# A change to a kernel

A Trainium2 kernel in raw Bass. Each change is traced through the code before it is run; then its result is given, and at the end why.

## The inputs

From the reference program:

~~~python
D_MODEL = 1024
BATCH = 1
SEQ = 256
DEPTH = 2
GRID_W = 64
CTX_LEN = 256
EPS = 1e-6
F32 = jnp.float32
MLA_HEADS = 4
MLA_Q_RANK = 256
MLA_KV_RANK = 128
MLA_NOPE = 64
MLA_ROPE = 32
MLA_V = 64
MLA_QK = MLA_NOPE + MLA_ROPE
Q_BLOCK = 128
ROPE_BASE = 10000.0
HG_HEADS = 4
HG_DK = 64
HG_DV = 64
ML_HEADS = 4
ML_DK = 64
ML_DV = 64
RT_HEADS = 4
RT_DK = 64
RT_DV = 64
CHUNK = 64
N_BRANCH = 4
BRANCH_W = 256
D_FF = 4 * D_MODEL
IN_SIZES = (
    MLA_Q_RANK, MLA_KV_RANK, MLA_ROPE,
    HG_HEADS * HG_DK, HG_HEADS * HG_DV, HG_HEADS * HG_DK, HG_HEADS * HG_DK, HG_HEADS * HG_DV,
    ML_HEADS * ML_DK, ML_HEADS * ML_DK, ML_HEADS * ML_DV, ML_HEADS * ML_DV, 4 * ML_HEADS,
    RT_HEADS * RT_DK, RT_HEADS * RT_DK, RT_HEADS * RT_DV, RT_HEADS * RT_DV,
    N_BRANCH * D_MODEL,
)
IN_WIDTH = sum(IN_SIZES)
kernel_name = 'hybrid_mla_hgrn2_mlstm_retention_dit'
~~~

The reference program's inputs, by name, type and shape:

~~~text
x: float32 [1, 256, 1024]
c: float32 [1, 1024]
ctx: float32 [1, 256, 1024]
c_ctx: float32 [1024]
w_mod: float32 [2, 1024, 6144]
b_mod: float32 [2, 6144]
norm1_g: float32 [2, 1024]
norm2_g: float32 [2, 1024]
w_in: float32 [2, 1024, 7856]
mla_qa_g: float32 [2, 256]
mla_kva_g: float32 [2, 128]
w_uq: float32 [2, 256, 384]
w_ukv: float32 [2, 128, 512]
mla_qn_g: float32 [2, 96]
mla_kn_g: float32 [2, 96]
hg_lb_raw: float32 [2, 256]
hg_norm_g: float32 [2, 64]
ml_gate_b: float32 [2, 16]
ml_norm_g: float32 [2, 64]
rt_decay_logit: float32 [2, 2, 4]
rt_norm_g: float32 [2, 64]
w_branch: float32 [2, 4, 256, 1024]
w_out: float32 [2, 1024, 1024]
w_ff1: float32 [2, 1024, 4096]
w_ff2: float32 [2, 4096, 1024]
~~~

## The kernel

This version passes the check below. Parts that the changes do not touch are left out, as marked.

~~~python
from contextlib import ExitStack
import concourse.bass as bass
from concourse import mybir
ALU = mybir.AluOpType
ACT = mybir.ActivationFunctionType
F32 = mybir.dt.float32
F32R = mybir.dt.float32r
BF16 = mybir.dt.bfloat16
U16 = mybir.dt.uint16
AX_X = mybir.AxisListType.X
P = 128
D = 1024
# ... lines 13 to 18 stand in the diff
HD = 64
QK = 96
# ... lines 21 to 24 left out
SLOTS = 3
SLOT = KD * 256 + 2 * 256
# ... lines 27 to 33 left out
MLA, HG, ML, RT = range(4)
# ... lines 35 to 40 left out
class Signal:
    def __init__(self, sem, reached):
        self.sem, self.reached, self.count, self.events = sem, reached, 0, {}
    def up(self, event):
        self.count += 1
        self.events[event] = self.count
        return self.sem, 1
    def at(self, event):
        return self.sem, self.reached.get(event, 1)
# ... lines 50 to 66 left out
FIRST_TILES = [(name, j) for name in ("hff", "hfb") for j in range(2)]
# ... lines 68 to 79 left out
def part_key(l, part):
    return (part[0], l) + part[1:]
# ... lines 82 to 91 left out
def next_part(part):
    return PARTED[PARTED.index(part) + 1]
def ff_block(l, f):
    half, i = divmod(f, 2 * KD)
    return ("ff1", l, KD * half + i) if i < KD else ("ff2", l, i - KD, half)
# ... lines 97 to 133 left out
def build(nc, io, reached):
    with ExitStack() as ctx:
        def sb(name, cols, dt=F32):
            return ctx.enter_context(nc.sbuf_tensor(name, [P, cols], dt))
        signals = {}
# ... lines 139 to 145 stand in the diff
        par = sb("par", 2 * NPAR)
        SQ = sb("SQ", 2 * T)[:, :].rearrange("p (a t) -> p a t", a=2)
        RS = sb("RS", 2 * T)[:, :].rearrange("p (a t) -> p a t", a=2)
        SG = sb("SG", 3 * T)[:, :].rearrange("p (a t) -> p a t", a=3)
        zero4 = sb("zero4", 4)[:, :]
        aroot = sb("aroot", 8 + 32)
# ... lines 152 to 155 left out
        cs = sb("cs", KD * 2)
        wide = sb("wide", KD * 46)[:, :].rearrange("p (k c) -> p k c", k=KD)
        KROPE = sb("krope", T)[:, :]
        modt = sb("modt", 2 * 96)
        coef = sb("coef", 2 * 32)
        lbt = sb("lbt", 16)
# ... lines 162 to 176 stand in the diff
        def unit(i, n=1):
            return arena[:, i * T:(i + n) * T]
        crow_mixer = unit(38, 4).rearrange("p (s k) -> p s k", s=2)
# ... lines 180 to 183 left out
        def tab(name, rows=P):
            a, b = TF[name]
            return tf[0:rows, a:b]
# ... lines 187 to 198 left out
            return unit(4 * i, 4).rearrange("p (k c) -> p k c", k=KD)
# ... lines 200 to 206 stand in the diff
        H_HI, H_LO = [part(i, KD).rearrange("p (k t) -> p k t", k=KD) for i in (52, 12)]
        W_PARTS = [(part(60, 4), part(8, 4)), (part(0, 4), part(4, 4))]
# ... lines 209 to 220 stand in the diff
        XR = unit(0, KD).rearrange("p (k t) -> p k t", k=KD)
# ... lines 222 to 229 left out
        OUT_HI = {n: part(20 + i, 2).rearrange("p (j t) -> p j t", j=2) for n, i in OUT_HIGH.items()}
        OUT_LO = {n: part(8 + 2 * (n % 2), 2).rearrange("p (j t) -> p j t", j=2) for n in OUT_HIGH}
# ... lines 232 to 238 stand in the diff
        FT = unit(8, 4).rearrange("p (h t) -> p h t", h=HEADS)
# ... lines 240 to 287 left out
        product = signal("product")
# ... lines 289 to 308 left out
        s_sum = signal("squares_summed")
# ... lines 310 to 333 left out
        s_mh = signal("mixer_high")
# ... lines 335 to 344 left out
        place = {key: n for n, key in enumerate(plan)}
# ... lines 346 to 381 left out
        for n, key in enumerate(plan):
            slot_count[n % SLOTS] += 16 * len(sources(key))
            ready.append(slot_count[n % SLOTS])
        def weights(pe, key, cols=None):
# ... lines 386 to 404 left out
        def _(pe):
            turn = [0]
            holder = {}
            def bank(name, fixed=None):
# ... lines 409 to 411 left out
                if before is not None and frees:
                    sig, event = frees[before]
                    pe.wait_ge(*signals[sig].at(event))
# ... lines 415 to 423 left out
            def split(l, part):
                kind, c = part[0], 256
                if kind == "in":
                    a, b = IN_COLS[part[1]]
                    c = b - a
                return [w[:, 0:KD * c].rearrange("p (k c) -> p k c", k=KD) for w in (high_of(part), low_of(l, part))]
            def parted(key, l, part, j, x_hi, x_lo, n, first=None, m=P, fixed=None):
                w_hi, w_lo = split(l, part)
                ps = bank(key, fixed)
                c = slice(j * P, j * P + m)
                for k in range(KD):
                    if j == 0 and k % 4 == 0:
                        pe.wait_ge(*s_ml.at(("w", l, part, k // 4)))
                    if first:
                        pe.wait_ge(*s_ml.at((first, l, k)))
                    pe.matmul(ps[0:m, 0:n], w_hi[:, k, c], x_hi[:, k, 0:n], start=(k == 0), stop=False)
                    pe.matmul(ps[0:m, 0:n], w_hi[:, k, c], x_lo[:, k, 0:n], start=False, stop=False)
                    last = pe.matmul(ps[0:m, 0:n], w_lo[:, k, c], x_hi[:, k, 0:n], start=False, stop=(k == KD - 1))
                last.then_inc(*product.up(key))
            def value_step(l, name, j, k, ps):
                w_hi, w_lo = split(l, ("in", name))
# ... lines 445 to 453 stand in the diff
                nt = T if l == 0 else LAT
                key = (name, l, j)
                new_last[("in", l, name)] = key
                if name in VALUES:
                    ps = bank(key)
# ... lines 459 to 474 stand in the diff
                ps = bank(("mg", l, 0))
                for i in range(4):
                    last = pe.matmul(ps[:, i * 16:(i + 1) * 16], SG[64:96, 0, i * P:(i + 1) * P], tab("sel16")[64:96],
# ... lines 478 to 490 left out
            def condition_rows():
                for q in range(4):
                    ps = bank(("crow", q), fixed=q - ROTATING)
                    pe.wait_ge(*s_sil.at("row"))
                    pe.matmul(ps[:, :], ones_row, crow_row[:, q * T:(q + 1) * T], start=True, stop=True)\
                        .then_inc(*product.up(("crow", q)))
# ... lines 497 to 505 left out
            def first_rows(i):
                if i == 0:
                    pe.wait_ge(*s_sil.at("wide"))
                ps = bank(("mrow", i), fixed=-2 + i % 2)
                for x in range(2):
                    pe.wait_ge(s_first[2 * i + x].sem, 16)
                    last = modulate_rows(ps, first_block(2 * i + x), x, x == 0, x == 1)
                last.then_inc(*product.up(("mrow", i)))
# ... lines 514 to 520 left out
            def first_products(l):
                tiles = [(bank((name, l, j)), name, j) for name, j in FIRST_TILES]
                if l == 0:
                    first_columns(0)
                    warm(4)
                for k in range(KD):
# ... lines 527 to 543 stand in the diff
                    if pair:
                        first_columns(pair)
            def norm_sum(l, w):
# ... lines 547 to 556 stand in the diff
                pe.wait_ge(*s_sum.at(("sum", l, w, KD - 2)))
                for s, a, ps in sums:
                    pe.matmul(ps[:, 0:LAT], tab("ones"), ACC[:, 0, a], start=True, stop=False)
                for s, a, ps in sums:
                    pe.wait_ge(*s_sq.at(("sq", l, w, KD - 1, s)))
                    pe.matmul(ps[:, 0:LAT], tab("ones"), ACC[:, KD - 1, a], start=False, stop=True)\
                        .then_inc(*product.up(("ss", l, w, s)))
                busy(("norm", l, w), 5)
            def spread(key, columns, nt, m=P):
                ps = bank(key)
                for s in range(nt):
                    last = pe.matmul(ps[0:m, s * P:(s + 1) * P], columns[:, s:s + 1].broadcast_to([P, m]),
                                     tab("ident"), start=True, stop=True)
                last.then_inc(*product.up(key))
# ... lines 571 to 577 stand in the diff
                last_round = 1 if l == 0 else 0
                for m in ms:
                    j, i = divmod(m, 2)
                    slot = weights(pe, ("gate", l, n, j))
                    wb = slot[:, 2048:2560].rearrange("p (k c) -> p k c", k=2)
                    if (n, m) not in ahead:
                        gate(l, n, m)
                    if n in OUT_HIGH:
                        branch_parted(l, n, j, i, nt)
                    else:
                        if m == 0:
                            pe.wait_ge(*s_og.at(("og", n, l, last_round)))
                        dense(("br", l, n, m), wb, i * P, OUT[:, n % 2], 2, nt)
                    if i:
                        new_last[("gate", l, n, j)] = ("br", l, n, m)
            def branch_parted(l, n, j, i, nt):
                w_hi, w_lo = branch_high(n, j), branch_low(l, n, j)
# ... lines 595 to 861 left out
            def mla_heads(l):
# ... lines 863 to 872 left out
                for s in range(nq):
                    for j in range(2):
# ... lines 875 to 884 stand in the diff
                    dense(("aq", l, b), w, b * P, AQL, 2, nt)
# ... lines 886 to 954 left out
            def ff_multiply(l, f):
# ... lines 956 to 958 left out
                w_hi, w_lo = [w.rearrange("p (k c) -> p k c", k=kt) for w in ff_parts(l, f)]
# ... lines 960 to 973 left out
            def ff_first(l):
                nt = T if l == 0 else LAT
                tiles = [(f, j, bank(ff_product(l, f, j))) for f in range(2) for j in range(2)]
                for k in range(KD):
                    pe.wait_ge(*s_h.at(("h", l, 1, k)))
                    for f, j, ps in tiles:
                        w_hi, w_lo = [w.rearrange("p (k c) -> p k c", k=KD)[:, k, j * P:(j + 1) * P] for w in ff_parts(l, f)]
# ... lines 981 to 985 left out
                    for f, j, ps in tiles:
                        w_hi = ff_parts(l, f)[0].rearrange("p (k c) -> p k c", k=KD)[:, k, j * P:(j + 1) * P]
# ... lines 988 to 993 left out
            for l in range(DEPTH):
# ... lines 995 to 1056 left out
                gate(l, MLA, AHEAD[l] - 1)
# ... lines 1058 to 1064 stand in the diff
                ff_first(l)
                for f in range(1, FF_STEPS):
# ... lines 1067 to 1069 left out
        def _(sp):
            def load(n):
# ... lines 1072 to 1080 left out
                for a, b, src in sources(key):
                    sp.dma_start(ring[:, base + a:base + b], src).then_inc(loaded[n % SLOTS].sem, 16)
            sp.dma_start(csv, io["c"]).then_inc(s_cond.sem, 16)
            sp.dma_start(crow_row, io["c_rows"][0:1]).then_inc(s_crow_mixer.sem, 16)
            for i in range(2):
                sp.dma_start(X[:, 4 * i:4 * i + 4], io["x"][:, 4 * i:4 * i + 4]).then_inc(s_input[i].sem, 16)
            def load_first(i):
                for x in range(2):
                    a = (i + FIRST * x) * 2048
# ... lines 1090 to 1099 stand in the diff
                _, _, src = sources(plan[i])[0]
                sp.dma_start(ring[:, i * SLOT + 1024:i * SLOT + 2048], src[:, 1024:2048]).then_inc(loaded[i].sem, 16)
            load_first(3)
# ... lines 1103 to 1110 left out
            for n in range(3, len(plan)):
# ... lines 1112 to 1124 left out
                if plan[n] == ff_block(0, 2):
                    sp.wait_ge(*product.at(("wo", 0, KD - 1)))
                    sp.dma_start(crow, io["c_rows"]).then_inc(s_crow.sem, 16)
                if plan[n] == ("in", 1, "hq"):
                    for i, ks in enumerate((slice(0, 6), slice(6, KD))):
                        sp.wait_ge(*s_x.at(("x", 0, 1, ks.stop - 1)))
                        sp.dma_start(io["spill"][:, ks], X[:, ks, 0:LAT]).then_inc(s_spill[i].sem, 16)
# ... lines 1132 to 1145 left out
            for ks in (slice(0, 4), slice(4, 7), slice(7, KD)):
                sp.wait_ge(*s_x.at(("x", DEPTH - 1, 1, ks.stop - 1)))
                sp.dma_start(io["out"][:, ks], X[:, ks, 0:LAT]).then_inc(s_out.sem, 16)
            sp.wait_ge(s_out.sem, 3 * 16)
        @block.scalar
        def _(act):
            def square(l, w, k):
# ... lines 1153 to 1155 left out
                if l > 0 or w > 0:
                    x = (l if w else l - 1, 0 if w else 1, k)
                    if k == KD - 1:
                        for s in range(n // LAT):
                            a = slice(s * LAT, (s + 1) * LAT)
                            act.wait_ge(*s_x.at(("x", *x) if (s + 1) * LAT == n else ("first", *x)))
# ... lines 1162 to 1167 left out
            def norm(l, w):
# ... lines 1169 to 1183 left out
                for s in range(1 if l == 0 and w == 0 else n // LAT):
                    ps = read(act, ("ss", l, w, s))
                    freed(("ss", l, w, s), "squares", ("ln", l, w, s))
                    a = slice(0, n) if l == 0 and w == 0 else slice(s * LAT, (s + 1) * LAT)
                    r = RS[:, 0, a]
                    act.activation(r, ps[:, 0:a.stop - a.start], ACT.Ln, bias=tab("eps")).then_inc(*s_sq.up(("ln", l, w, s)))
                    act.wait_ge(*s_sq.at(("ln", l, w, s)))
# ... lines 1191 to 1199 stand in the diff
                            act.wait_ge(*s_nrm.at(("first", l, w)))
# ... lines 1201 to 1203 left out
                        b = inner(l) if l and w else a
                        last = act.activation(high[:, k, b], raw[:, k, a], ACT.Identity, bias=shift[:, k, s:s + 1])
# ... lines 1206 to 1212 left out
            def first_high(x):
                for i, name in enumerate(("hff", "hfb")):
# ... lines 1215 to 1217 left out
                    act.activation(high_of(("in", name))[:, c], ring[:, i * SLOT:i * SLOT + 2048][:, c], ACT.Copy)\
                        .then_inc(*s_mh.up(("w", 0, ("in", name), x)))
            def first_rows(i):
                ps = read(act, ("mrow", i))
                freed(("mrow", i), "modulation_rows", ("row", i))
                if i >= 2:
                    act.wait_ge(*product.at(("mcol", i - 2)))
                act.activation(SQ[:, 0, 256 * (i % 2):256 * (i % 2) + 256], ps[:, 0:256], ACT.Copy)\
                    .then_inc(*s_row.up(("row", i)))
            def condition_rows():
                act.wait_ge(s_crow.sem, 16)
                act.activation(crow, crow, ACT.Silu).then_inc(*s_sil.up("rows"))
# ... lines 1230 to 1232 left out
            def part_high(l, part):
# ... lines 1234 to 1238 left out
                raw = weights(act, part_key(l, part))
# ... lines 1240 to 1242 left out
                for x in range(2):
                    act.activation(hi[:, h * x:h * (x + 1)], raw[:, h * x:h * (x + 1)], ACT.Copy)\
                        .then_inc(*s_mh.up(("w", l, part, x)))
                if part[0] == "gate" and part[1] in OUT_HIGH:
# ... lines 1247 to 1249 left out
                    act.activation(branch_high(n, j), raw[:, 2048:2560].rearrange("p (k c) -> p k c", k=2), ACT.Copy)\
                        .then_inc(*s_mh.up(("branch", l, n, j)))
            def out_high(n, l):
                nt = T if l == 0 else LAT
                for j in range(2):
                    act.wait_ge(*s_og.at(("og", n, l, j)))
                    act.activation(OUT_HI[n][:, j, 0:nt], OUT[:, n % 2, j, 0:nt], ACT.Copy).then_inc(*s_mh.up(("out", l, n, j)))
# ... lines 1257 to 1265 left out
            def gate_high(l):
                raw = weights(act, ("in", l, "mo"))[:, 2048:2048 + KD * 48]
                act.activation(MG_W[:, :, 64:80], raw[:, 0:KD * 16].rearrange("p (k c) -> p k c", k=KD), ACT.Copy)
                act.activation(MG_W[:, :, 0:32], raw[:, KD * 16:KD * 48].rearrange("p (k c) -> p k c", k=KD), ACT.Copy)\
                    .then_inc(*s_mh.up(("mg", l)))
            def gate_rows(l):
                ps = read(act, ("mgp", l))
                freed(("mgp", l), "projected_scalar", ("mgc", l))
                act.activation(SG[0:96, 0, :], ps[0:96, :], ACT.Copy).then_inc(*s_pa.up(("mgc", l)))
            def rope_rows(l):
                ps = read(act, ("krope", l))
                freed(("krope", l), "mla_scalar", ("krope", l))
                act.activation(KROPE, ps[:, :], ACT.Copy).then_inc(*s_aa.up(("krope", l)))
            def merged_high(l, ks):
# ... lines 1280 to 1286 stand in the diff
                elif f > 2:
                    act.wait_ge(*product.at(ff_product(l, f - 4 if f == 4 else f - 2)))
                raw = weights(act, ff_block(l, f))
                for x in range(2):
                    a = slice(1024 * x, 1024 * (x + 1))
                    act.activation(ff_parts(l, f)[0][:, a], raw[:, a], ACT.Copy).then_inc(*s_whi.up((l, f, x)))
            def hidden(l, m):
# ... lines 1294 to 1303 left out
                act.activation(HID_HI[:, m % 16, inner(l)], r, ACT.Square).then_inc(*s_f1.up(("high", l, m)))
# ... lines 1305 to 1341 left out
            def hgrn_cross(l):
                n = T if l == 0 else LAT
                for j in range(2):
                    for d in range(2):
# ... lines 1346 to 1349 left out
                        act.activation(o, i, ACT.Copy).then_inc(*s_hx.up(("x128", l, j, d)))
# ... lines 1351 to 1353 left out
                for h in range(HEADS):
                    ps = read(act, ("h256", l, h))
                    freed(("h256", l, h), "hgrn_cross", ("x256", l, h))
                    act.activation(XP2[:, h, :], ps[:, :], ACT.Copy).then_inc(*s_hx.up(("x256", l, h)))
            def branch_features(n, l):
# ... lines 1359 to 1367 left out
                for j in range(2):
                    ps = read(act, ("os", n, l, j))
                    freed(("os", n, l, j), "branch_raw", ("oln", n, l, j))
                    act.activation(RS[:, j, 0:nt], ps[:, 0:nt], ACT.Ln, bias=tab("eps")).then_inc(*s_oa.up(("oln", n, l, j)))
                for j in range(2):
                    act.wait_ge(*s_oa.at(("oln", n, l, j)))
                    act.activation(RS[:, j, 0:nt], RS[:, j, 0:nt], ACT.Exp, scale=-0.5).then_inc(*s_oa.up(("ort", n, l, j)))
            def branch_tokens(l):
                rounds = range(2 if l == 0 else 1)
                act.wait_ge(*s_lp.at(("add", l, HEADS - 1)))
# ... lines 1378 to 1381 left out
                for g in rounds:
# ... lines 1383 to 1389 stand in the diff
                freed(("gt", l, n, m), "merge_gate", ("sg", l, n, m))
                i = MERGES.index((l, n, m))
                if i >= 3:
                    before = MERGES[i - 3]
                    act.wait_ge(*(s_mv.at(("mp", *before)) if before[1] == HG else s_ma.at(("acc", *before))))
                act.activation(SG[:, i % 3, 0:nt], ps[:, 0:nt], ACT.Tanh, scale=0.5).then_inc(*s_sg.up(("sg", l, n, m)))
            def merge(l, n, ms=range(KD), ahead=()):
                for m in ms:
                    if m % 2 == 0:
                        part_high(l, next_part(("gate", n, m // 2)))
                    if m not in ahead:
                        gate(l, n, m)
                    if n == MLA and m >= 2:
                        merged_high(l, [m - 2])
            def log_sigmoid_parts(a, b, src):
                act.activation(a, src, ACT.Abs).then_inc(*s_la.up(("ls", "abs", act_step[0])))
                act.wait_ge(*s_la.at(("ls", "abs", act_step[0])))
                act.activation(a, a, ACT.Exp, scale=-1.0).then_inc(*s_la.up(("ls", "exp", act_step[0])))
# ... lines 1408 to 1424 left out
            def mlstm(l):
# ... lines 1426 to 1429 left out
                act.activation(EMT[:, 0:nt // P, :], ps[:, 0:nt // 2].rearrange("p (s g) -> p s g", g=64), ACT.Exp,
                               scale=-1.0).then_inc(*s_la.up(("em", l)))
# ... lines 1432 to 1442 left out
            def retention_decay(l, h):
                if h == 0:
                    act.wait_ge(s_rtab.sem, 16 * (l + 1))
                    act.wait_ge(*s_rv.at(("lgam", l)))
                for d, (far, e) in enumerate(((RADF, RD[h]), (RADB, RDB))):
                    if h and d:
                        act.wait_ge(*s_rp.at(("d", l, h - 1)))
                    act.activation(e, far, ACT.Exp, scale=lgam(l, d, h)).then_inc(*s_ra.up(("e", l, h, d)))
# ... lines 1451 to 1533 left out
            for l in range(DEPTH):
# ... lines 1535 to 1577 left out
                mlstm(l)
                part_high(l, ("in", "ql"))
# ... lines 1580 to 1585 stand in the diff
                branch_features(RT, l)
                gate(l, RT, 0)
# ... lines 1588 to 1603 left out
                for j in range(2):
                    ps = read(act, ("rb", l, j))
                    freed(("rb", l, j), "branch_raw", ("rb", l, j))
                    act.activation(RS[:, j, 0:nt], ps[:, 0:nt], ACT.Copy).then_inc(*s_oa.up(("rb", l, j)))
# ... lines 1608 to 1614 left out
                for f in range(FF_STEPS):
                    first = ff_block(l, f)[0] == "ff1"
# ... lines 1617 to 1628 left out
        def _(dve):
            def norm(l, w):
                n = T if (w == 0 or l == 0) else LAT
                if l == 0 and w == 0:
                    for k in range(1, KD, 2):
# ... lines 1634 to 1653 stand in the diff
                            part_low(l, ("in", "hff"), [1])
                            part_low(l, ("in", "hfb"), [1])
                        first_modulation(k // 2)
                    for s in range(n // LAT):
# ... lines 1658 to 1660 left out
                        if k == 0 and s:
                            last.then_inc(*s_nrm.up(("first", l, w)))
                        last = dve.scalar_tensor_tensor(out=raw[:, k, a], in0=X[:, k, a], scalar=coefv[:, l, w, k, s:s + 1],
                                                        in1=RS[:, 0, a], op0=ALU.mult, op1=ALU.mult)
                    last.then_inc(*s_nrm.up(("n", l, w, k)))
                    if k % 2 or (k and (l or w)):
                        input_low(l, w, k - 1)
# ... lines 1668 to 1674 stand in the diff
                for s in range(n // LAT):
                    a = slice(s * LAT, (s + 1) * LAT)
                    b = inner(l) if l and w else a
                    last = dve.scalar_tensor_tensor(out=low[:, k, b], in0=raw[:, k, a],
                                                    scalar=modv[:, l, 24 * w + k, s:s + 1], in1=high[:, k, b],
                                                    op0=ALU.add, op1=ALU.subtract)
                last.then_inc(*s_hl.up((("ml", "hl")[w], l, k)))
            def sum_square(l, w, k):
                n = T if (w == 0 or l == 0) else LAT
                dve.wait_ge(*s_sq.at(("sq", l, w, k)))
                if k > 1:
                    dve.wait_ge(*s_sum.at(("sum", l, w, k - 1)))
                dve.tensor_tensor(ACC[:, 0, 0:n], ACC[:, 0, 0:n], ACC[:, k, 0:n], ALU.add)\
                    .then_inc(*s_sum.up(("sum", l, w, k)))
            def part_low(l, part, halves=range(2)):
                i = place[part_key(l, part)]
                raw = ring[:, (i % SLOTS) * SLOT:(i % SLOTS + 1) * SLOT]
                hi, lo = high_of(part), low_of(l, part)
                a, b = IN_COLS[part[1]] if part[0] == "in" else (0, 256)
                h = KD * (b - a) // 2
                for x in halves:
                    c = slice(h * x, h * (x + 1))
                    dve.wait_ge(*s_mh.at(("w", l, part, x)))
                    dve.tensor_tensor(lo[:, c], raw[:, c], hi[:, c], ALU.subtract).then_inc(*s_ml.up(("w", l, part, x)))
                if part[0] == "gate" and part[1] in OUT_HIGH:
                    n, j = part[1:]
                    dve.wait_ge(*s_mh.at(("branch", l, n, j)))
                    dve.tensor_tensor(branch_low(l, n, j), raw[:, 2048:2560].rearrange("p (k c) -> p k c", k=2),
                                      branch_high(n, j), ALU.subtract).then_inc(*s_ml.up(("branch", l, n, j)))
            def out_low(n, l):
                nt = T if l == 0 else LAT
                for j in range(2):
                    dve.wait_ge(*s_mh.at(("out", l, n, j)))
                    dve.tensor_tensor(OUT_LO[n][:, j, 0:nt], OUT[:, n % 2, j, 0:nt], OUT_HI[n][:, j, 0:nt], ALU.subtract)\
                        .then_inc(*s_ml.up(("out", l, n, j)))
            def gate_low(l):
# ... lines 1711 to 1713 left out
                dve.wait_ge(*s_mh.at(("mg", l)))
                dve.tensor_tensor(MG_W[:, :, 80:96], gate, MG_W[:, :, 64:80], ALU.subtract)
                dve.tensor_tensor(MG_W[:, :, 32:64], rope, MG_W[:, :, 0:32], ALU.subtract).then_inc(*s_ml.up(("mg", l)))
            def merged_low(l, ks):
# ... lines 1718 to 1724 stand in the diff
                i = place[ff_block(l, f)]
                raw = ring[:, (i % SLOTS) * SLOT:(i % SLOTS + 1) * SLOT]
                hi, lo = ff_parts(l, f)
                for x in range(2):
                    a = slice(1024 * x, 1024 * (x + 1))
                    dve.wait_ge(*s_whi.at((l, f, x)))
                    dve.tensor_tensor(lo[:, a], raw[:, a], hi[:, a], ALU.subtract).then_inc(*s_wlo.up((l, f, x)))
                new_last[ff_block(l, f)] = ff_product(l, f) if f == 2 else (l, f, 1)
            def hidden(l, m):
                nt = T if l == 0 else LAT
                dve.wait_ge(*s_f1.at(("high", l, m)))
# ... lines 1736 to 1738 left out
            def first_modulation(i):
# ... lines 1740 to 1743 left out
                dve.tensor_tensor(m, ps[:, 0:8].rearrange("p (j x s) -> p j x s", j=2, x=2),
                                  b.unsqueeze(3).broadcast_to([P, 2, 2, 2]), ALU.add).then_inc(*s_mod.up(("first", i)))
                dve.wait_ge(*s_mod.at(("first", i)))
                k = slice(2 * i, 2 * i + 2)
                dve.scalar_tensor_tensor(out=coefv[:, 0, 0, k], in0=modv[:, 0, 8 + 2 * i:10 + 2 * i, :], scalar=1.0,
                                         in1=prm(0, "g1")[:, k].unsqueeze(2).broadcast_to([P, 2, 2]),
                                         op0=ALU.add, op1=ALU.mult).then_inc(*s_mod.up(("coef", 0, 0, i)))
# ... lines 1751 to 1885 left out
            def scale(tile, rows, t0, t1, L):
# ... lines 1887 to 1899 left out
                dve.tensor_tensor(F_AT[2 * L], f[:, :, :, 0], f[:, :, :, 1], ALU.mult).then_inc(*s_hd.up(("gate", l, 2 * L)))
# ... lines 1901 to 1914 left out
                    scale(tile, rows, LAT, T, L).then_inc(*s_hd.up(("ctx" + side if L < 128 else side, l, 2 * L)))
# ... lines 1916 to 1959 left out
            def merge(l, n, ms=range(KD), parts=True):
                nt = T if l == 0 else LAT
                for m in ms:
                    if m % 2 == 0 and parts:
                        part_low(l, next_part(("gate", n, m // 2)))
                    dve.wait_ge(*s_sg.at(("sg", l, n, m)))
                    ps = read(dve, ("br", l, n, m))
                    freed(("br", l, n, m), "merge_product", ("mp", l, n, m))
                    g = SG[:, MERGES.index((l, n, m)) % 3, 0:nt]
                    dve.scalar_tensor_tensor(out=ACC[:, m, 0:nt] if n == HG else g, in0=g, scalar=1.0, in1=ps[:, 0:nt],
                                             op0=ALU.add, op1=ALU.mult)\
                        .then_inc(*s_mv.up(("mp", l, n, m)))
                    if n == MLA and m >= 2:
                        merged_low(l, [m - 2])
# ... lines 1974 to 2082 left out
            def retention_turn(l):
                for x, src in enumerate((RQ, RK)):
# ... lines 2085 to 2094 left out
                    dve.tensor_tensor(v, v, tmp, ALU.add).then_inc(*s_rv.up(("rot", l, x)))
# ... lines 2096 to 2113 left out
            def mla_latents(l):
                nt = T if l == 0 else LAT
                merge(l, ML, [0], parts=False)
# ... lines 2117 to 2124 stand in the diff
                    last = dve.scalar_tensor_tensor(out=AQL[:, j, 0:nt], in0=AQL[:, j, 0:nt], scalar=prm(l, "qa")[:, j:j + 1],
                                                    in1=ps[:, 0:nt], op0=ALU.mult, op1=ALU.mult)
                last.then_inc(*s_av.up(("qln", l)))
                ps = read(dve, ("kvb", l))
# ... lines 2129 to 2134 stand in the diff
                    dve.tensor_copy(AQ[:, b, 0:nt], ps[:, 0:nt]).then_inc(*s_av.up(("aqc", l, b)))
                for b in range(2):
# ... lines 2137 to 2352 left out
        def _(pool):
            def merge(l, n, ms=range(KD)):
                nt = T if l == 0 else LAT
                for m in ms:
                    pool.wait_ge(*s_mv.at(("mp", l, n, m)))
                    before = MERGES[MERGES.index((l, n, m)) - KD]
                    if before[1] != HG:
                        pool.wait_ge(*s_ma.at(("acc", *before)))
                    pool.tensor_tensor(ACC[:, m, 0:nt], ACC[:, m, 0:nt], SG[:, MERGES.index((l, n, m)) % 3, 0:nt], ALU.add)\
                        .then_inc(*s_ma.up(("acc", l, n, m)))
# ... lines 2363 to 2369 left out
            def mlstm(l):
                for h in range(HEADS):
                    for d in range(2):
                        pool.wait_ge(*s_la.at(("exp", l, h, d)))
                        m = tabb(("mf", "mb")[d]).rearrange("p (s t) -> p s t", s=2)
                        parts = (0, 4) if l == 0 else (0,)
# ... lines 2376 to 2382 left out
            def add(l, h):
# ... lines 2384 to 2388 left out
            def retention_decay(l, h):
                for d, e in enumerate((RD[h], RDB)):
                    pool.wait_ge(*s_ra.at(("e", l, h, d)))
                    pool.tensor_tensor(e[:, 0:512], e[:, 0:512], tabb(("mf", "mb")[d]), ALU.mult)\
                        .then_inc(*s_rp.up(("dm", l, h, d)))
                pool.wait_ge(*s_rp.at(("dm", l, h, 1)))
                pool.tensor_tensor(RD[h], RD[h], RDB, ALU.add).then_inc(*s_rp.up(("d", l, h)))
# ... lines 2396 to 2539 left out
~~~

## The check

Each version is built for the chip and then run in the instruction-level simulator with its race detector on. The run must end, and the outputs must be finite and agree with the reference within bounds. A version can fail by a data race, a semaphore race, a deadlock, NaN or inf, wrong values, a read of memory that it has not written, or a refusal by the build. The simulator fills memory that was never written with NaN and refuses most reads of bytes that still belong to an earlier tile.

## Change 1, to the kernel above

~~~diff
--- before.py
+++ after.py
@@ -13,6 +13,8 @@
 KD = D // P
 LAT = 256
 INNER = 92
+BEGINS = {"H": 0, "X": 65}
+PADDED = {"H": 128, "X": 128}
 T = 512
 DEPTH = 2
 HEADS = 4
@@ -139,7 +141,6 @@
         def signal(name):
             signals[name] = Signal(ctx.enter_context(nc.semaphore(name)), reached.get(name, {}))
             return signals[name]
-        whi = [sb("whi0", KD * 256, F32R)[:, :]]
         tf = sb("tf", NTF)
         tb = sb("tb", NTB, BF16)
         pair_mask = tb[:, TB["pair"][0]:TB["pair"][1]].bitcast(U16)
@@ -162,15 +163,18 @@
         small = sb("small", 256)
         sm = sb("sm", 64)
         dotted = SQ.rearrange("p a t -> p (a t)")
+        whi = [sb("whi0", KD * 256, F32R)[:, :]]
         with ExitStack() as shared:
-            H, OUT, ACC, arena, X, ring, crow = [shared.enter_context(nc.sbuf_tensor(name, [P, units * T], F32))
+            H, OUT, ACC, arena, X, ring, crow = [shared.enter_context(nc.sbuf_tensor(name, [P, units * T + PADDED.get(name, 0)], F32))
                                   for name, units in (("H", KD), ("OUT", 4), ("ACC", KD), ("arena", 45), ("X", KD),
                                                       ("ring", SLOTS * SLOT // T), ("crow", 4))]
-        parts = ctx.enter_context(nc.sbuf_tensor("parts", [P, (3 * KD + 4 + 45 + SLOTS * SLOT // T + 4) * T], F32R))
-        whi.append(parts[:, 88 * T:92 * T])
+        parts = ctx.enter_context(nc.sbuf_tensor("parts", [P, (3 * KD + 4 + 45 + SLOTS * SLOT // T + 4) * T + sum(PADDED.values())], F32R))
+        def place_of(i):
+            return i * T + sum(PADDED.get(name, 0) for name, first in BEGINS.items() if i >= first)
+        whi.append(parts[:, place_of(88):place_of(88) + 4 * T])
         crow = crow[:, :].rearrange("p (s k) -> p s k", s=2)
-        X = X[:, :].rearrange("p (k t) -> p k t", k=KD)
-        H = H[:, :].rearrange("p (k t) -> p k t", k=KD)
+        X = X[:, PADDED["X"]:].rearrange("p (k t) -> p k t", k=KD)
+        H = H[:, PADDED["H"]:].rearrange("p (k t) -> p k t", k=KD)
         ACC = ACC[:, :].rearrange("p (k t) -> p k t", k=KD)
         OUT = OUT[:, :].rearrange("p (n j t) -> p n j t", n=2, j=2)
         PS = [ctx.enter_context(nc.psum_tensor(f"ps{b}", [P, T], F32)) for b in range(ROTATING + 2)]
@@ -200,7 +204,7 @@
         def home(b):
             return ACC[:, 2:6].rearrange("p k t -> p (k t)") if b == 15 else unit(HOMES[b], 4)
         def part(i, n):
-            return parts[:, i * T:(i + n) * T]
+            return parts[:, place_of(i):place_of(i) + n * T]
         def inner(l):
             return slice(0, T) if l == 0 else slice(INNER, INNER + LAT)
         HID_HI, HID_LO = [part(i, 16).rearrange("p (m t) -> p m t", m=16) for i in (20, 36)]
@@ -209,12 +213,13 @@
         NR = unit(8, KD).rearrange("p (k t) -> p k t", k=KD)
         def ff_parts(l, f):
             if f == 2:
-                a = 73 * T + (place[ff_block(l, f)] % SLOTS) * SLOT
+                a = place_of(73) + (place[ff_block(l, f)] % SLOTS) * SLOT
                 return whi[0], parts[:, a:a + 2048]
             return W_PARTS[f % 2]
         def ff_freed(l, f):
             return product.at(ff_product(l, 2)) if f == 2 else s_wlo.at((l, f, 1))
-        M_HI, M_LO = [part(i, KD).rearrange("p (k t) -> p k t", k=KD) for i in (0, 65)]
+        M_HI, M_LO = [[parts[:, place_of(i) - a:place_of(i) - a + KD * T].rearrange("p (k t) -> p k t", k=KD)
+                       for a in (0, T // 4 - INNER)] for i in (0, 65)]
         A_HI, A_LO = [part(i, KD).rearrange("p (k t) -> p k t", k=KD) for i in (44, 52)]
         HQ_HI = part(52, 4)
         MG_W = part(12, 2)[:, 0:KD * 96].rearrange("p (k c) -> p k c", k=KD)
@@ -232,7 +237,7 @@
         def high_of(part):
             return HQ_HI if part == ("in", "hq") else whi[PARTED.index(part) % 2]
         def low_of(l, part):
-            a = 73 * T + (place[part_key(l, part)] % SLOTS) * SLOT
+            a = place_of(73) + (place[part_key(l, part)] % SLOTS) * SLOT
             return parts[:, a:a + SLOT]
         LATE = unit(0, 4).rearrange("p (h t) -> p h t", h=HEADS)
         EARLY = unit(4, 4).rearrange("p (h t) -> p h t", h=HEADS)
@@ -445,9 +450,9 @@
                 t = slice(j * P, (j + 1) * P)
                 if j == 0 and k % 4 == 0:
                     pe.wait_ge(*s_ml.at(("w", l, ("in", name), k // 4)))
-                pe.matmul(ps[:, 0:256], M_HI[:, k, t], w_hi[:, k, :], start=(k == 0), stop=False)
-                pe.matmul(ps[:, 0:256], M_HI[:, k, t], w_lo[:, k, :], start=False, stop=False)
-                last = pe.matmul(ps[:, 0:256], M_LO[:, k, t], w_hi[:, k, :], start=False, stop=(k == KD - 1))
+                pe.matmul(ps[:, 0:256], M_HI[l][:, k, t], w_hi[:, k, :], start=(k == 0), stop=False)
+                pe.matmul(ps[:, 0:256], M_HI[l][:, k, t], w_lo[:, k, :], start=False, stop=False)
+                last = pe.matmul(ps[:, 0:256], M_LO[l][:, k, t], w_hi[:, k, :], start=False, stop=(k == KD - 1))
                 if k == KD - 1:
                     last.then_inc(*product.up((name, l, j)))
             def proj(l, name, j):
@@ -459,16 +464,16 @@
                     for k in range(KD):
                         value_step(l, name, j, k, ps)
                 else:
-                    parted(key, l, ("in", name), j, M_HI, M_LO,
+                    parted(key, l, ("in", name), j, M_HI[l], M_LO[l],
                            nt if name in ("hq", "hg", "mq", "mo", "rq", "rg", "ql") else T)
             def gate_products(l):
                 new_last[("in", l, "mo")] = ("mgp", l)
                 pe.wait_ge(*s_ml.at(("mg", l)))
                 ps = bank(("mgp", l))
                 for k in range(KD):
-                    for x in (M_HI, M_LO):
-                        last = pe.matmul(ps[0:96, :], MG_W[:, k, :], x[:, k, :], start=(k == 0 and x is M_HI),
-                                         stop=(k == KD - 1 and x is M_LO))
+                    for x in (M_HI[l], M_LO[l]):
+                        last = pe.matmul(ps[0:96, :], MG_W[:, k, :], x[:, k, :], start=(k == 0 and x is M_HI[l]),
+                                         stop=(k == KD - 1 and x is M_LO[l]))
                 last.then_inc(*product.up(("mgp", l)))
             def gate_columns(l):
                 pe.wait_ge(*s_pa.at(("mgc", l)))
@@ -527,17 +532,21 @@
                     pair = k // 2 + 1 if l == 0 and k % 2 == 0 and k // 2 + 1 < FIRST else None
                     pe.wait_ge(*s_h.at(("h", l, 0, k)))
                     for ps, name, j in tiles:
-                        w_hi, w_lo = [w[:, k, j * P:(j + 1) * P] for w in split(l, ("in", name))]
+                        w_hi = split(l, ("in", name))[0][:, k, j * P:(j + 1) * P]
+                        if k % 4 == 0:
+                            pe.wait_ge(*s_mh.at(("w", l, ("in", name), k // 4)))
+                        pe.matmul(ps[:, :], w_hi, M_HI[l][:, k, :], start=(k == 0), stop=False)
+                    for ps, name, j in tiles:
+                        w_lo = split(l, ("in", name))[1][:, k, j * P:(j + 1) * P]
                         if k % 4 == 0:
                             pe.wait_ge(*s_ml.at(("w", l, ("in", name), k // 4)))
-                        pe.matmul(ps[:, :], w_hi, M_HI[:, k, :], start=(k == 0), stop=False)
-                        pe.matmul(ps[:, :], w_lo, M_HI[:, k, :], start=False, stop=False)
+                        pe.matmul(ps[:, :], w_lo, M_HI[l][:, k, :], start=False, stop=False)
                     if pair:
                         first_rows(pair)
                     pe.wait_ge(*s_hl.at(("ml", l, k)))
                     for ps, name, j in tiles:
                         w_hi = split(l, ("in", name))[0][:, k, j * P:(j + 1) * P]
-                        last = pe.matmul(ps[:, :], w_hi, M_LO[:, k, :], start=False, stop=(k == KD - 1))
+                        last = pe.matmul(ps[:, :], w_hi, M_LO[l][:, k, :], start=False, stop=(k == KD - 1))
                         if k == KD - 1:
                             last.then_inc(*product.up((name, l, j)))
                             new_last[("in", l, name)] = (name, l, j)
@@ -547,10 +556,9 @@
                 n = T if (w == 0 or l == 0) else LAT
                 if l == 0 and w == 0:
                     ps = bank(("ss", l, w, 0), fixed=0)
-                    for k in range(1, KD, 2):
-                        pe.wait_ge(*s_sum.at(("sum", l, w, k)))
-                        last = pe.matmul(ps[:, 0:n], tab("ones"), ACC[:, k - 1, 0:n], start=(k == 1), stop=(k == KD - 1))
-                    last.then_inc(*product.up(("ss", l, w, 0)))
+                    pe.wait_ge(*s_sum.at(("sum", l, w, "all")))
+                    pe.matmul(ps[:, 0:n], tab("ones"), ACC[:, 0, 0:n], start=True, stop=True)\
+                        .then_inc(*product.up(("ss", l, w, 0)))
                     return
                 sums = [(s, slice(s * LAT, (s + 1) * LAT), bank(("ss", l, w, s), fixed=None if s else 0))
                         for s in range(n // LAT)]
@@ -571,7 +579,7 @@
             def gate(l, n, m):
                 j, i = divmod(m, 2)
                 weights(pe, ("gate", l, n, j))
-                parted(("gt", l, n, m), l, ("gate", n, j), i, M_HI, M_LO, T if l == 0 else LAT,
+                parted(("gt", l, n, m), l, ("gate", n, j), i, M_HI[l], M_LO[l], T if l == 0 else LAT,
                        fixed=m % 2 if n in (HG, ML) else None)
             def merge(l, n, ms=range(KD), ahead=()):
                 nt = T if l == 0 else LAT
@@ -875,10 +883,11 @@
                         last = pe.matmul(ps[:, s:s + 1], QL_SQ[j][:, s * P:(s + 1) * P], tab("ones")[:, 0:1],
                                          start=(j == 0), stop=(j == 1))
                 last.then_inc(*product.up(("qls", l)))
-                merge(l, ML, [1])
+                gate(l, ML, 1)
                 pe.wait_ge(*s_av.at(("rec", l)))
                 spread(("qlb", l), aroot[:, 4:8], nq)
                 spread(("kvb", l), aroot[:, 0:4], 4)
+                merge(l, ML, [1], ahead=[(ML, 1)])
                 pe.wait_ge(*s_av.at(("qln", l)))
                 w = weights(pe, ("up", l))[:, 0:768].rearrange("p (k c) -> p k c", k=2)
                 for b in range(3):
@@ -1058,7 +1067,7 @@
                 merge(l, MLA, ahead=[(MLA, m) for m in range(AHEAD[l])])
                 for b in range(4):
                     for j in range(2):
-                        parted(("wo", l, 2 * b + j), l, ("out", b), j, A_HI, A_LO, nt,
+                        parted(("wo", l, 2 * b + j), l, ("out", b), j, A_HI[:, :, inner(l)], A_LO[:, :, inner(l)], nt,
                                "a" if b + j == 0 else None)
                     new_last[("out", l, b)] = ("wo", l, 2 * b + 1)
                 norm_sum(l, 1)
@@ -1090,10 +1099,10 @@
                     sp.dma_start(unit(4 * (2 * i + x), 4), io["w_mod"][:, a:a + 2048]).then_inc(s_first[2 * i + x].sem, 16)
             sp.dma_start(tf[:, :], io["tables"]).then_inc(s_tab.sem, 16)
             sp.dma_start(par[:, :], io["params"]).then_inc(s_par.sem, 16)
+            load_first(0)
             for i in range(2):
                 _, _, src = sources(plan[i])[0]
                 sp.dma_start(ring[:, i * SLOT:i * SLOT + 1024], src[:, 0:1024]).then_inc(s_half[i].sem, 16)
-            load_first(0)
             load_first(1)
             load_first(2)
             for i in range(2):
@@ -1191,9 +1200,9 @@
                     act.activation(r, r, ACT.Exp, scale=-0.5).then_inc(*s_sq.up(("rt", l, w, s)))
                 shift = modv[:, l, 24 * w:24 * w + KD, :]
                 if l == 0 and w == 0:
+                    first_rows(0)
                     first_high(0)
-                    first_rows(0)
-                high, raw = (H_HI, NR) if w else (M_HI, ACC)
+                high, raw = (H_HI, NR) if w else (M_HI[l], ACC)
                 for k in range(KD):
                     for s in range(n // LAT):
                         if k == 0 and s + 1 < n // LAT:
@@ -1280,7 +1289,7 @@
                 nt = T if l == 0 else LAT
                 for k in ks:
                     act.wait_ge(*s_ma.at(("acc", l, MLA, k)))
-                    act.activation(A_HI[:, k, 0:nt], ACC[:, k, 0:nt], ACT.Copy, scale=0.5).then_inc(*s_mh.up(("a", l, k)))
+                    act.activation(A_HI[:, k, inner(l)], ACC[:, k, 0:nt], ACT.Copy, scale=0.5).then_inc(*s_mh.up(("a", l, k)))
             def split_high(l, f):
                 if f == 2:
                     act.wait_ge(*product.at(("wo", l, 5)))
@@ -1383,7 +1392,6 @@
                     act.wait_ge(*s_ov.at(("sum", ML, l, g)))
                     act.activation(broot[:, g, :], bsum[:, g, :], ACT.Sqrt, bias=tab("eps"), scale=1.0 / HD)\
                         .then_inc(*s_oa.up(("ort", ML, l, g)))
-                retention_decay(l, 0)
             def gate(l, n, m):
                 nt = T if l == 0 else LAT
                 ps = read(act, ("gt", l, n, m))
@@ -1580,6 +1588,7 @@
                 branch_tokens(l)
                 mla_keys(l)
                 part_high(l, ("gate", ML, 0))
+                retention_decay(l, 0)
                 mla_latents(l)
                 mla_head_norms(l)
                 merge(l, ML, ML_FILL)
@@ -1634,20 +1643,25 @@
                         dve.wait_ge(*s_sq.at(("sq", l, w, k)))
                         dve.tensor_tensor(ACC[:, k - 1, :], ACC[:, k - 1, :], ACC[:, k, :], ALU.add)\
                             .then_inc(*s_sum.up(("sum", l, w, k)))
+                        if k > 1:
+                            dve.wait_ge(*s_sum.at(("sum", l, w, k)))
+                            event = ("sum", l, w, "all" if k == KD - 1 else k - 1)
+                            dve.tensor_tensor(ACC[:, 0, :], ACC[:, 0, :], ACC[:, k - 1, :], ALU.add).then_inc(*s_sum.up(event))
                     for i in range(2):
                         dve.wait_ge(s_input[i].sem, 16)
                     for q in range(4):
                         ps = read(dve, ("crow", q))
                         freed(("crow", q), "mixer_condition_rows", q)
                         dve.tensor_copy(unit(38 + q), ps[:, :]).then_inc(*s_row_mixer.up(q))
-                    part_low(l, ("in", "hff"), [0])
-                    part_low(l, ("in", "hfb"), [0])
                     dve.wait_ge(s_par.sem, 16)
                     first_modulation(0)
                 if l == 0 and w == 0:
                     dve.wait_ge(*s_sq.at(("rt", l, w, 0)))
                 raw = NR if w else ACC
                 for k in range(KD):
+                    if l == 0 and w == 0 and k == 1:
+                        part_low(l, ("in", "hff"), [0])
+                        part_low(l, ("in", "hfb"), [0])
                     if l == 0 and w == 0 and k and k % 2 == 0:
                         input_low(l, w, k - 1)
                         if k == 4:
@@ -1668,7 +1682,7 @@
                 input_low(l, w, KD - 1)
             def input_low(l, w, k):
                 n = T if (w == 0 or l == 0) else LAT
-                raw, high, low = (NR, H_HI, H_LO) if w else (ACC, M_HI, M_LO)
+                raw, high, low = (NR, H_HI, H_LO) if w else (ACC, M_HI[l], M_LO[l])
                 dve.wait_ge(*s_h.at(("h", l, w, k)))
                 if l and not w:
                     dve.wait_ge(s_spill[k // 6].sem, 16)
@@ -1718,7 +1732,7 @@
                 nt = T if l == 0 else LAT
                 for k in ks:
                     dve.wait_ge(*s_mh.at(("a", l, k)))
-                    dve.scalar_tensor_tensor(out=A_LO[:, k, 0:nt], in0=ACC[:, k, 0:nt], scalar=0.5, in1=A_HI[:, k, 0:nt],
+                    dve.scalar_tensor_tensor(out=A_LO[:, k, inner(l)], in0=ACC[:, k, 0:nt], scalar=0.5, in1=A_HI[:, k, inner(l)],
                                              op0=ALU.mult, op1=ALU.subtract)\
                         .then_inc(*s_ml.up(("a", l, k)))
             def split_low(l, f):
@@ -2117,8 +2131,6 @@
                 dve.wait_ge(*s_aa.at(("kvrt", l)))
                 dve.wait_ge(*s_aa.at(("qlrt", l)))
                 dve.reciprocal(aroot[:, 0:4 + nt // P], aroot[:, 0:4 + nt // P]).then_inc(*s_av.up(("rec", l)))
-                part_low(l, next_part(("gate", ML, 0)))
-                merge(l, ML, [1])
                 ps = read(dve, ("qlb", l))
                 freed(("qlb", l), "mla_vector", ("qln", l))
                 for j in range(2):
@@ -2129,6 +2141,8 @@
                 freed(("kvb", l), "mla_vector", ("kvn", l))
                 dve.scalar_tensor_tensor(out=AKV, in0=AKV, scalar=prm(l, "kva"), in1=ps[:, :],
                                          op0=ALU.mult, op1=ALU.mult).then_inc(*s_av.up(("kvn", l)))
+                part_low(l, next_part(("gate", ML, 0)))
+                merge(l, ML, [1])
                 for b in range(3):
                     ps = read(dve, ("aq", l, b))
                     freed(("aq", l, b), "mla_vector", ("aqc", l, b))
~~~

### Trace

1. The diff, in order.
- Constants: `BEGINS`, `PADDED`, 128 spare columns in front of H and of X.
- Allocation: `whi0` moves to just before the shared tensors. H, X and `parts` grow. `place_of` replaces `i * T`, and X and H views skip their pads.
- `part`, `ff_parts` and `low_of` use `place_of`. `M_HI` and `M_LO` become pairs, the layer 1 view 36 columns lower.
- PE `value_step`, `proj`, `gate_products`, `gate`: indexed by `l`.
- `first_products`: high products wait on `s_mh`, low products follow in a second loop.
- `norm_sum(0, 0)`: one matmul on `ACC[:, 0]` after event "all". DVE adds the partial sums.
- `mla_heads`: gate ML 1, spreads, then merge.
- A_HI and A_LO use `inner(l)` columns in the writers and in "wo".
- SP: `load_first(0)` before the half weights.
- ACT: `first_rows(0)` before `first_high(0)`; `retention_decay(l, 0)` later.
- DVE: first `part_low` calls move into the k loop at k == 1; in `mla_latents`, `part_low` and `merge(l, ML, [1])` move after kvn.

2. Do the F32 and F32R layouts still coincide? SLOT is 2560, so the ring has 15 units. In units the starts are H 0, OUT 8, ACC 12, arena 20, X 65, ring 73, crow 88. H data begins at column 128, and `place_of(0)` = 128. OUT begins at 4224 = `place_of(8)`. The X tensor begins at 65*512+128, its data 128 later, and `place_of(65)` = 65*512+256. The ring begins at 73*512+256 = `place_of(73)`; crow agrees likewise. `parts` has 92*512+256 columns, the same as the seven tensors together. They coincide.

3. Is there room? Growth is 256 columns, 1 KiB per partition. The widths of `tf`, `tb` and `par` are not printed, so no total can be formed. `whi0` keeps its size.

4. Bounds of the shifted views: T // 4 - INNER = 36. `M_HI[1]` covers columns 92 to 4187, inside H (0 to 4223). `M_LO[1]` starts 36 columns before X's data, inside the X pad, and ends 36 before the end of X. Both stay in bounds, at 4-byte element addresses.

5. Does `M_LO[1]` trample X data still needed? Slice k covers X[k-1] columns 476..511 and X[k] columns 0..475. In layer 1 `input_low(l, w, k - 1)` follows the DVE read `in0=X[:, k, a]`, so slice k-1 touches only X[k-2] and X[k-1], already consumed by DVE; the squares precede `rt`. The spill DMA reads `X[:, ks, 0:LAT]`, columns 0..255. Slice 6 reaches X[5] only at 476..511, outside it, and slices 0..5 wait `s_spill[0]`, 6 and 7 `s_spill[1]`. No overlap arises.

6. Does `M_HI[1]` meet old feed-forward weights? `W_PARTS[1]` lies in units 0 to 7. Writing `M_HI[1]` slice 4 touches the tail of unit 3, which slice 4 did not touch before. The writes follow the `rt` of layer 1, which needs the sums of squares of every X slice, so every layer 0 product is done.

7. All 512 columns of `M_HI[1]` are written: with w = 0, `b` equals `a`, and n = T gives both halves. `gate_products` compares `x is M_HI[l]`; the list returns one object, so start and stop flags fall on the first and last of 16 matmuls.

8. A_HI in layer 1: written at columns 92..347 by `A_HI[:, k, inner(l)]` with 256 source columns. "wo" is passed `A_HI[:, :, inner(l)]` and reads `0:n`, n = 256. Every read column is written. Do columns 256..347, newly written, hold somebody else's live data? The writes wait `("acc", l, MLA, k)`, behind the last branch product for that k. Most of the layer 1 tenants of arena units 24 to 39 stand in lines left out; nothing printed shows a reader that still needs those columns.

9. `norm_sum(0, 0)`. The DVE increments are: k=1 gives 1; k=3 gives 2, then ACC[0] += ACC[2] gives 3; k=5 gives 4, then 5; k=7 gives 6, and "all" gives 7. Before each second add it waits for the sum of its own k. All increments come from one engine, and a wait at 4 includes the earlier add into ACC[0] at 3. The Vector engine needs that semaphore for a same-engine read after write, as the Trainium skill says of VectorE's DRAIN, and it is present. The k=5 pair add reads ACC[4] and ACC[5], untouched by the others. PE waits for 7, reads ACC[0] once, and the total holds all eight slices. DVE overwrites ACC[0] only after `rt`, which is behind that matmul.

10. Startup order, run by hand. Does the swap close a cycle? ACT: `rt`, `first_rows(0)`, `first_high(0)`, high k=0. `first_rows(0)` needs PE "mrow" 0, which needs only "wide" and two DMAs, now issued earlier. DVE `first_modulation(0)` needs the columns PE makes from those rows, which no longer wait behind `first_high`. DVE then does k=0; ACT makes h 0. At k=1 DVE runs `part_low`, whose waits `("w", 0, ..., 0)` come from `first_high(0)`, issued by ACT before high k=0. PE at k=0 takes h 0 and `s_mh`, does high products, then waits `s_ml` from DVE at k=1. `part_low` waits for nothing of PE. PE then runs `first_rows(1)` and waits `("ml", 0, 0)`, which DVE gives at the end of k=1, with coefficients for k 0 and 1 already made. At k=2 DVE wants columns 1, which PE makes after that. Each arrow goes forward.

11. `first_products` memory. `w_hi` is read after `s_mh`, which ACT increments on the copy that writes it; `w_lo` after `s_ml`. At k=4 both waits return for the second halves. In the third loop `w_hi` is already covered. In layer 1 `part_high` raises the same event names.

12. `mla_heads` against `mla_latents`. PE: gate ML 1 uses fixed bank 1, with weights gate ML 0 (i = 1, so no new `s_ml` wait), then `rec`, qlb, kvb, br ML 1, `qln`, aq. DVE: rec, qlb, kvb, `part_low`, merge 1, aqc. The orders match. The rotating banks of br, qlb, kvb pass to qlb, kvb, br: the same three banks. Their former tenants, the last ot of ML, br ML 0 and rr 0, are freed by DVE work ahead of `rec` in both orders, so none can depend on later work. `part_low` waits only on ACT's `s_mh`.

13. Removed block: `retention_decay(l, 0)` keeps its waits on `s_rtab` and `lgam`, and its consumers wait `("e", ...)`. A later write only lengthens the wait after earlier tenants. Could `mla_keys` or `part_high` need Pool work queued behind the decay? Pool's program order is left out, so this stays unsettled; printed lines show no such need.

14. SP: `load_first(0)` fills arena units 0 to 7, the halves go to the ring, each with its own semaphore. Only issue order alters.

15. No fault is found. The riskiest new access is `M_LO[1]` overlapping the tail of the preceding X slice; `input_low(l, w, k - 1)` placed after the read of X[k], with the spill ending at LAT, closes it. The unseen Pool order and arena tenants leave some doubt. The forecast is a pass.

Verdict before the run: it passes the check (chance of passing: 80 in 100).

### Result

The version passed the check. It also gave the right result on a Trainium2 chip.

## Why change 1 passed

A near version failed with a data race:

~~~text
RaceCondition: Single-core race (core 0)
WRITE(parts) without proper synchronization with prior op READ(X) which is DVE instruction #804, but this WRITE is only synchronized with DVE instructions through #803.
Prior Instruction I-14026 : DVE TensorScalarPtr out=[dt.float32@ACC_set+512:[[4096, 128], [1, 256]]] in=[dt.float32@X_set+512:[[4224, 128], [1, 256]], dt.float32@coef_set+34:[[64, 128], [1, 1]], dt.float32@RS_set:[[1024, 128], [1, 256]]] op0=AluOpType.mult reverse0=False op1=AluOpType.mult reverse1=False apply_transpose=False is_tensor_scalar_addr=False is_scalar_tensor_tensor=True is_tensor_tensor_scan=False negate_second_output=False 
[cut]
~~~

From that version to this one:

~~~diff
--- before.py
+++ after.py
@@ -14,5 +14,5 @@
 LAT = 256
 INNER = 92
-ENDS = {"H": 8, "OUT": 12, "X": 73}
+BEGINS = {"H": 0, "X": 65}
 PADDED = {"H": 128, "X": 128}
 T = 512
@@ -171,11 +171,11 @@
         parts = ctx.enter_context(nc.sbuf_tensor("parts", [P, (3 * KD + 4 + 45 + SLOTS * SLOT // T + 4) * T + sum(PADDED.values())], F32R))
         def place_of(i):
-            return i * T + sum(PADDED.get(name, 0) for name, end in ENDS.items() if i >= end)
+            return i * T + sum(PADDED.get(name, 0) for name, first in BEGINS.items() if i >= first)
         whi.append(parts[:, place_of(88):place_of(88) + 4 * T])
         crow = crow[:, :].rearrange("p (s k) -> p s k", s=2)
-        X = X[:, 0:KD * T].rearrange("p (k t) -> p k t", k=KD)
-        H = H[:, 0:KD * T].rearrange("p (k t) -> p k t", k=KD)
+        X = X[:, PADDED["X"]:].rearrange("p (k t) -> p k t", k=KD)
+        H = H[:, PADDED["H"]:].rearrange("p (k t) -> p k t", k=KD)
         ACC = ACC[:, :].rearrange("p (k t) -> p k t", k=KD)
-        OUT = OUT[:, 0:4 * T].rearrange("p (n j t) -> p n j t", n=2, j=2)
+        OUT = OUT[:, :].rearrange("p (n j t) -> p n j t", n=2, j=2)
         PS = [ctx.enter_context(nc.psum_tensor(f"ps{b}", [P, T], F32)) for b in range(ROTATING + 2)]
         def unit(i, n=1):
@@ -219,6 +219,6 @@
         def ff_freed(l, f):
             return product.at(ff_product(l, 2)) if f == 2 else s_wlo.at((l, f, 1))
-        M_HI, M_LO = [[parts[:, place_of(i) + a:place_of(i) + a + KD * T].rearrange("p (k t) -> p k t", k=KD)
-                       for a in (0, INNER)] for i in (0, 65)]
+        M_HI, M_LO = [[parts[:, place_of(i) - a:place_of(i) - a + KD * T].rearrange("p (k t) -> p k t", k=KD)
+                       for a in (0, T // 4 - INNER)] for i in (0, 65)]
         A_HI, A_LO = [part(i, KD).rearrange("p (k t) -> p k t", k=KD) for i in (44, 52)]
         HQ_HI = part(52, 4)
~~~

The tightest place is `M_LO[1]`, which overlays X while layer 1 still reads X. DVE reads X[k], then `input_low(l, w, k - 1)` writes low slice k-1. That write first executes `dve.wait_ge(*s_h.at(("h", l, w, k)))` with its own k, here one behind. It therefore vouches for DVE reads up to X[k-1] (likely: the ACT wait on `("n", l, w, k)` is left out), not the X[k] reads just issued.

Here the view starts 36 columns below X's data, so slice k-1 covers X[k-2] columns 476..511 and X[k-1] columns 0..475. All of that lies behind the wait.

In the near version `place_of(65)` is 65*512+128, the start of X's data, and the view adds 92. Slice k-1 then reaches X[k] columns 0..91. The message shows it: the prior read is `X_set+512`, which is X[1] columns 0..255, and the write is covered only through #803 while that read is #804. Program order on DVE did not satisfy the checker; this rule comes from the message. Moving the spare columns in front and shifting by `T // 4 - INNER` turns the spill backwards. Whether the near version misbehaves on a chip is not run.

The trace in hindsight. The forecast was right, and step 5 found the right place and the right columns: X[k-2] from 476 and X[k-1] to 475. Its closing reason is true of the code but does not close the hazard: "follows the DVE read `in0=X[:, k, a]`", repeated in step 15 as "placed after the read of X[k]". The near version has that same order and raced; what closes it is the wait on `("h", l, 0, k-1)` together with a view that never reaches X[k]. The counts in steps 2, 4, 7 and 9 recompute as written. Steps 8 and 13 rested on left-out lines about arena tenants and Pool order; the result settles those doubts for this check.

To carry over. When a view is shifted over a buffer that the same engine is still reading, compute which slice the shifted write spills into and check that the semaphore wait before the write covers that slice's reads, since program order alone did not satisfy the checker here.
